# A change to a kernel

A Trainium2 kernel in raw Bass. Each change is traced through the code before it is run; then its result is given, and at the end why.

## The inputs

From the reference program:

~~~python
D_MODEL = 1024
BATCH = 1
SEQ = 256
DEPTH = 1
DEC_BATCH = 8
DEC_SEQ = 4
PAST_LEN = 2048
PAGE_SIZE = 128
HEAD_DIM = 64
N_ATT_HEADS = 12
ATT_WIDTH = N_ATT_HEADS * HEAD_DIM
CONV_GROUPS = 4
CONV_WIDTH = D_MODEL - ATT_WIDTH
CONV_K = 3
DILATION_PATTERNS = ((128, 1), (512, 4), (2048, 16))
WINDOW_MAX = max(w for w, _ in DILATION_PATTERNS)
Q_BLOCK = 128
ROPE_THETA = 10000.0
N_EXPERTS = 32
TOP_K = 4
D_FF = D_MODEL
SWIGLU_ALPHA = 1.702
SWIGLU_LIMIT = 7.0
MOE_BLOCK = 128
NORM_EPS = 1e-6
NEG_INF = -1e30
IN_PROJ_WIDTH = 3 * ATT_WIDTH + 3 * CONV_WIDTH
IN_SPLITS = (ATT_WIDTH, 2 * ATT_WIDTH, 3 * ATT_WIDTH,
             3 * ATT_WIDTH + CONV_WIDTH, 3 * ATT_WIDTH + 2 * CONV_WIDTH)
kernel_name = 'hybrid_dilated_attn_shortconv_moe_step'
_drawn_inputs = setup_inputs
def setup_inputs(seed: int = 0) -> dict:
    key = jax.random.key(seed)
    ks = jax.random.split(key, 32)
    f32 = jnp.float32
    wbuf = min(WINDOW_MAX, PAST_LEN)
    def nrm(k, shape, scale=1.0):
        return jax.random.normal(k, shape, f32) * scale
    L = DEPTH
    return {
        'x_prompt': nrm(ks[0], (BATCH, SEQ, D_MODEL)),
        'x_sample': nrm(ks[1], (DEC_BATCH, DEC_SEQ, D_MODEL)),
        'cache_k': nrm(ks[2], (L, DEC_BATCH, wbuf, N_ATT_HEADS, HEAD_DIM)),
        'cache_v': nrm(ks[3], (L, DEC_BATCH, wbuf, N_ATT_HEADS, HEAD_DIM)),
        'state_conv': nrm(ks[4], (L, DEC_BATCH, CONV_K - 1, CONV_WIDTH)),
        'c_prompt': nrm(ks[5], (BATCH, D_MODEL)),
        'c_sample': nrm(ks[6], (DEC_BATCH, D_MODEL)),
        'w_ada': nrm(ks[7], (L, D_MODEL, 6 * D_MODEL), D_MODEL ** -0.5),
        'b_ada': nrm(ks[8], (L, 6 * D_MODEL), 0.02),
        'g_norm_mix': 1.0 + nrm(ks[9], (L, D_MODEL), 0.02),
        'w_in': nrm(ks[10], (L, D_MODEL, IN_PROJ_WIDTH), D_MODEL ** -0.5),
        'conv_w': nrm(ks[11], (L, CONV_K, CONV_WIDTH), CONV_K ** -0.5),
        'g_attn_out': 1.0 + nrm(ks[12], (L, ATT_WIDTH), 0.02),
        'g_conv_out': 1.0 + nrm(ks[13], (L, CONV_WIDTH), 0.02),
        'w_out': nrm(ks[14], (L, D_MODEL, D_MODEL), D_MODEL ** -0.5),
        'g_norm_ffn': 1.0 + nrm(ks[15], (L, D_MODEL), 0.02),
        'w_router': nrm(ks[16], (L, D_MODEL, N_EXPERTS), D_MODEL ** -0.5),
        'b_router': nrm(ks[17], (L, N_EXPERTS), 0.01),
        'w_gate': nrm(ks[18], (L, N_EXPERTS, D_MODEL, D_FF), D_MODEL ** -0.5),
        'b_gate': nrm(ks[19], (L, N_EXPERTS, D_FF), 0.01),
        'w_up': nrm(ks[20], (L, N_EXPERTS, D_MODEL, D_FF), D_MODEL ** -0.5),
        'b_up': nrm(ks[21], (L, N_EXPERTS, D_FF), 0.01),
        'w_down': nrm(ks[22], (L, N_EXPERTS, D_FF, D_MODEL), D_FF ** -0.5),
        'b_down': nrm(ks[23], (L, N_EXPERTS, D_MODEL), 0.01),
        'g_final': 1.0 + nrm(ks[24], (D_MODEL,), 0.02),
    }
def setup_inputs(seed=0):
    import zlib
    import numpy as np
    out = dict(_drawn_inputs(seed))
    spreads = {}
    factors = {'g_conv_out': 3.043,
     'b_router': 4.713,
     'b_gate': 21.771,
     'b_up': 27.427,
     'b_down': 25.168,
     'g_final': 8.153,
     'g_attn_out': 3.022}
    for name, (base, spread) in spreads.items():
        noise = np.random.default_rng([zlib.crc32(name.encode()), seed]).standard_normal(out[name].shape)
        drawn = base * np.exp(spread * noise) if base else spread * noise
        out[name] = __import__('jax').numpy.asarray(drawn.astype(out[name].dtype))
    for name, factor in factors.items():
        out[name] = (out[name] * factor).astype(out[name].dtype)
    return out
~~~

## The kernel

This version passes the check below. Parts that the changes do not touch are left out, as marked.

~~~python
import math
from contextlib import ExitStack
import concourse.bass as bass
from concourse import mybir
F32 = mybir.dt.float32
I32 = mybir.dt.int32
U32 = mybir.dt.uint32
ALU = mybir.AluOpType
ACT = mybir.ActivationFunctionType
AX = mybir.AxisListType
ds = bass.ds
P = 128
D = 1024
KD = D // P
SEQ = 256
NSEQ = 8
TS = 4
NSAMP = NSEQ * TS
NT = SEQ + NSAMP
HEADS = 12
HD = 64
PAIRS = HEADS // 2
ATT = HEADS * HD
CONV = D - ATT
KA, KC = ATT // P, CONV // P
NIN = 3 * ATT + 3 * CONV
# ... lines 27 to 30 left out
NEG = -1e30
LIMIT = 7.0
ALPHA = 1.702
SCALE = HD ** -0.5
RECENT = 4
# ... lines 36 to 43 stand in the diff
IN_PIECES = NIN // 256
OUT_PIECES = D // 256
FRONT_PIECES = ADA_PIECES + IN_PIECES + OUT_PIECES
EXP_PIECES = 12
EARLY = 8
# ... lines 49 to 55 left out
def program(nc, x_prompt, x_sample, cache_k, cache_v, state_conv, c_prompt, c_sample,
# ... lines 57 to 61 left out
    with ctx:
        def sb(name, shape, dt=F32):
            return ctx.enter_context(nc.sbuf_tensor(name, shape, dt))
        def sem(name):
            return ctx.enter_context(nc.semaphore(name))
        ring = sb("ring", [P, SLOTS, PIECE])
        xT = sb("xT", [P, KD, NT])
        hT = sb("hT", [P, KD, NT])
        NA = (2 * CHUNKS * ATT) + 3 * 3 * ATT + KD * NT
        arena = sb("arena", [P, NA])
        def view(off, *shape):
            n = math.prod(shape)
            a = arena[:, off:off + n]
            if len(shape) == 2:
                a = a.rearrange("p (a b) -> p a b", b=shape[1])
            if len(shape) == 3:
                a = a.rearrange("p (a b c) -> p a b c", b=shape[1], c=shape[2])
            return a
        o_k, o_v = 0, CHUNKS * ATT
        o_z = 2 * CHUNKS * ATT
        o_s = o_z + 9 * ATT
        K = view(o_k, CHUNKS, ATT)
        V = view(o_v, CHUNKS, ATT)
        Z = view(o_z, 3, 3 * ATT)
        scratch = view(o_s, KD, NT)
        xtok = view(o_z, 3, D)
        crow = view(o_z + 3 * D, D)
        csig = view(o_v, D)
        vrows = view(o_z + 4 * D, P)
        srows = view(o_z + 4 * D + P, CONV)
        rstd = view(o_k, NT)
        rstd_c = view(o_k + NT, NT)
        rope1 = view(o_v, ATT)
        rope2 = view(o_v + ATT, ATT)
        BCU = view(o_s, 3 * KC, NT)
        CES = view(o_s + 3 * KC * NT, KC, NSEQ * 6)
        NCS = 2 + 2 * NSEQ
        CO = view(o_s + 3 * KC * NT + KC * NSEQ * 6, KC, NCS)
        COT = view(o_s + 3 * KC * NT + KC * NSEQ * 6 + KC * NCS, CONV)
# ... lines 101 to 108 stand in the diff
        ye = view(o, 3, D)
        brow = [view(o + D * b, D) for b in range(3)]
        o += 3 * D
        gate_rows, up_rows = view(o, D), view(o + D, D)
        o_y = o; o += 2 * D
# ... lines 114 to 143 left out
        xe = view(o_s, KD * NT)
        actT = hT[:, :, :].rearrange("p k n -> p (k n)")
        ytok = view(0, 3, D)
        ident = sb("ident", [P, P])
        ones = sb("ones", [P, P])
        vec = sb("vec", [P, 86])
        mods = sb("mods", [P, 48, 9])
        gs1 = sb("gs1", [P, KD, 9])
        gs2 = sb("gs2", [P, KD, 9])
# ... lines 153 to 163 stand in the diff
        ps = ctx.enter_context(nc.psum_tensor("ps", [P, 8, 512], F32))
        g_mix, g_ffn, g_fin = vec[:, 48:56], vec[:, 56:64], vec[:, 64:72]
        g_cat = vec[:, 72:80]
        taps = vec[:, 80:86]
        piece_in = [sem(f"piece_in{s}") for s in range(SLOTS)]
        pieces_used = sem("pieces_used")
        pe_passed = sem("pe_passed")
        in_rows = sem("in_rows")
        in_x = sem("in_x")
        in_tab = sem("in_tab")
        in_moe = sem("in_moe")
        k_in = [sem(f"k_in{c}") for c in range(CHUNKS)]
        v_in = sem("v_in")
        k_used = sem("k_used")
        v_used = sem("v_used")
        out_kv = sem("out_kv")
        out_end = sem("out_end")
        dve_step = sem("dve_step")
        (vec_T, vec_copied, x_T, x_copied, silu, c_T, c_copied, c_sig,
         ones_set, x_sq, cat_sq, x1_sq, x2_sq, x_ss, att_ss, conv_ss,
         x1_ss, x2_ss, x_std, att_std, conv_std, x1_std, x2_std, h_ready,
         rope_done, qk_samp_T, q_blocks_set, qk_T, qk_copied, conv_rows_T, conv_rows, conv_last,
# ... lines 186 to 189 left out
         bcu_made, bcu_copied, k_stored, conv_stored) = (sem(n) for n in (
            "vec_T", "vec_copied", "x_T", "x_copied", "silu", "c_T", "c_copied", "c_sig",
            "ones_set", "x_sq", "cat_sq", "x1_sq", "x2_sq", "x_ss", "att_ss", "conv_ss",
            "x1_ss", "x2_ss", "x_std", "att_std", "conv_std", "x1_std", "x2_std", "h_ready",
            "rope_done", "qk_samp_T", "q_blocks_set", "qk_T", "qk_copied", "conv_rows_T", "conv_rows", "conv_last",
            "conv_done", "p_scores_made", "p_masked", "p_max", "p_exped", "p_normed", "p_T", "p_T_copied",
            "p_out_made", "p_out_copied", "cat_ready", "x1_ready", "mix_made", "bias_T", "bias_copied", "h2_ready",
            "logits_made", "h2_T", "h2_copied", "selected", "places_made", "gates_T", "acc0_made", "counts_ready",
# ... lines 198 to 208 stand in the diff
        hot_T_made, hot_T_ready = sem("hot_T_made"), sem("hot_T_ready")
        gate_made, up_made, gate_copied, up_copied, gate_T, up_T = (sem(n) for n in (
            "gate_made", "up_made", "gate_copied", "up_copied", "gate_T", "up_T"))
        g_biased, g_clipped, g_sig, u_biased, u_clipped, glu, act_ready = (sem(n) for n in (
            "g_biased", "g_clipped", "g_sig", "u_biased", "u_clipped", "glu", "act_ready"))
        down_made, ye_ready = sem("down_made"), sem("ye_ready")
        comb_made, acc_ready = sem("comb_made"), sem("acc_ready")
        moe_zeros = sem("moe_zeros")
        counts = {}
        def step(ins, signal, by=1):
            ins.then_inc(signal, by)
            counts[signal.name] = counts.get(signal.name, 0) + by
            return counts[signal.name]
# ... lines 222 to 246 left out
        def bank_pair(b, w):
            return ps[:, b:b + 2, :].rearrange("p b c -> p (b c)")[:, 0:w]
        @block.sync
        def _(sp):
# ... lines 251 to 259 left out
            sp.dma_start(srows[0:2 * NSEQ, :], state_conv.rearrange("l b j c -> (l b j) c")).then_inc(in_rows, 16)
            sp.dma_start(ident[:, :], c_ident).then_inc(in_rows, 16)
            sp.dma_start(xtok[:, 0:2, :], x_prompt.rearrange("b (t p) d -> p (b t) d", p=P)).then_inc(in_x, 16)
            sp.dma_start(xtok[0:NSAMP, 2, :], x_sample.rearrange("b t d -> (b t) d")).then_inc(in_x, 16)
            for dst, src in ((rope[:, :, :, :], c_rope), (lcp[:, :], c_lcp), (lcs[:, :], c_lcs), (lcn[:, :, :], c_lcn)):
                sp.dma_start(dst, src).then_inc(in_tab, 16)
# ... lines 266 to 271 left out
            def load_k(s):
                for c in range(CHUNKS):
                    if (not isinstance(s, int) or s > 0) and c < RECENT:
                        sp.wait_ge(k_used, (s - 1) * CHUNKS + (c + 1 if c < RECENT - 1 else CHUNKS))
                    sp.dma_start(K[:, c, :], key_rows(cache_k, s, c)).then_inc(k_in[c], 16)
            def load_v(s):
                if not isinstance(s, int) or s > 0:
                    sp.wait_ge(v_used, s)
                for c in range(CHUNKS):
                    sp.dma_start(V[:, c, :], key_rows(cache_v, s, c)).then_inc(v_in, 16)
# ... lines 282 to 300 left out
            def expert_piece(e, j):
# ... lines 302 to 306 left out
                src = (w_gate, w_up, w_down)[j // 4][0, ds(e, 1), r:r + 256, :]
# ... lines 308 to 311 left out
            with sp.Fori(1, NSEQ) as s:
# ... lines 313 to 316 left out
            with sp.Fori(1, NEXP) as e:
# ... lines 318 to 320 left out
        def _(pool):
            pool.wait_ge(rope_done, 6)
            pool.wait_ge(z_copied, 27)
            zk, zv = Z[:, :, ATT:2 * ATT], Z[:, :, 2 * ATT:3 * ATT]
            pool.dma_start(k_prompt.rearrange("l b (t p) h e -> p (l b t) (h e)", p=P), zk[:, 0:2, :]).then_inc(k_stored, 16)
            pool.dma_start(k_sample.rearrange("l b t h e -> (l b t) (h e)"), zk[0:NSAMP, 2, :]).then_inc(k_stored, 16)
            pool.dma_start(v_prompt.rearrange("l b (t p) h e -> p (l b t) (h e)", p=P), zv[:, 0:2, :]).then_inc(out_kv, 16)
            pool.dma_start(v_sample.rearrange("l b t h e -> (l b t) (h e)"), zv[0:NSAMP, 2, :]).then_inc(out_kv, 16)
            pool.wait_ge(conv_rows, 1)
            pool.dma_start(conv_prompt.rearrange("l b j c -> (l b j) c"), COT[0:2, :]).then_inc(conv_stored, 16)
            pool.dma_start(conv_sample.rearrange("l b j c -> (l b j) c"), COT[2:NCS, :]).then_inc(conv_stored, 16)
# ... lines 332 to 338 stand in the diff
                             (brrow[0:1, :], b_router), (iota, c_iota), (tri, c_tri)):
                pool.dma_start(dst, src).then_inc(in_moe, 16)
            for t, (t0, tn) in enumerate(TOK_TILES):
                pool.wait_ge(y_copied, 2 * (t) + 2)
                dst = y_prompt[0, t0:t0 + P, :] if t < 2 else y_sample.rearrange("b t d -> (b t) d")
                pool.dma_start(dst, ytok[0:tn, t, :]).then_inc(out_end, 16)
            pool.wait_ge(out_end, 16 * 3)
        @block.tensor
        def _(te):
            tr = te.transpose
            def take_wait():
                te.sem_inc(pe_passed, 1)
            def mm(out, a, b, first, last):
                return te.matmul(out, a, b, start=first, stop=last)
            te.wait_ge(in_rows, 16 * 11)
            te.wait_ge(in_x, 32)
            tr(ps[:, 0, 0:86], vrows[0:86, :], ident[0:86, 0:86])
            for c in range(KC):
                last = tr(ps[:, 0, 96 + 16 * c:112 + 16 * c], srows[0:16, c * P:(c + 1) * P], ident[0:16, 0:16])
            step(last, vec_T)
# ... lines 359 to 416 left out
            for hp in range(PAIRS):
                b = 7 if hp % 2 == 0 else 0
                if hp == 1:
                    te.wait_ge(q_blocks_set, 1)
                if hp >= 2:
                    te.wait_ge(qk_copied, hp - 2 + 1)
                for i in range(4):
                    src = Z[:, i % 2, (i // 2) * ATT + hp * P:(i // 2) * ATT + (hp + 1) * P]
# ... lines 425 to 427 left out
            te.wait_ge(qk_copied, PAIRS - 1 + 1)
# ... lines 429 to 431 left out
            def p_scores(h):
                hp, a = h // 2, HD * (h % 2)
# ... lines 434 to 443 left out
            for h in range(HEADS):
                if h + 1 < HEADS:
                    p_scores(h + 1)
                hp, a = h // 2, HD * (h % 2)
# ... lines 448 to 450 left out
                for i in range(3):
                    last = tr(ps[:, 3 + h % 2, i * P:(i + 1) * P], pP[h % 2][:, i * P:(i + 1) * P], ident[:, :])
                step(last, p_T)
# ... lines 454 to 456 left out
                ob = 5 + h % 2
                v0 = 2 * ATT + h * HD
                mm(ps[a:a + HD, ob, 0:P], Z[:, 0, v0:v0 + HD], pPT[h % 2][:, 0:P], True, True)
                for i in range(2):
                    last = mm(ps[a:a + HD, ob, P:2 * P], Z[:, i, v0:v0 + HD],
# ... lines 462 to 537 stand in the diff
            te.wait_ge(cat_ready, KD)
            for c in range(KD):
                n = ADA_PIECES + IN_PIECES + c // 2
                arrived(te, n)
                w = slot_w(n)
# ... lines 543 to 545 left out
                for k in range(KD):
                    last = mm(ps[:, b, 0:NT], w[:, k, (c % 2) * P:(c % 2 + 1) * P], hT[:, k, :], k == 0, k == KD - 1)
                last.then_inc(pieces_used if c % 2 else mix_made, 1)
            te.wait_ge(in_moe, 16 * 7)
            for j in range(2):
                for k in range(KD):
                    last = tr(ps[:, 0, j * 256 + k * 32:j * 256 + (k + 1) * 32], brow[j][0:NEXP, k * P:(k + 1) * P],
                              ident[0:NEXP, 0:NEXP])
            step(last, bias_T)
# ... lines 555 to 605 left out
            def tokens_by_weights(e, x, pieces, b, m, wait_pieces, made, by, wait_x=None):
                w = KD * m
                for k in range(KD):
# ... lines 609 to 614 left out
                    for half in range(parts(m)):
                        wc = min(w, 512)
                        for q in range(P // m):
                            c0 = q * w + half * 512
# ... lines 619 to 679 left out
            def expert(e, first, last):
                n = count(e)
                by_width(te, n, lambda N: gate_up(e, N))
                if not last:
                    n1 = count(e + 1)
                    if not first:
                        te.wait_ge(hot_T_ready, UNITS * e)
                        take_wait()
                    by_width(te, n1, lambda N: gather(e + 1, N))
                by_width(te, n, lambda N: rows_T(e, N, len(slot_tiles(N)) - 1))
                if not last:
                    te.wait_ge(xe_ready, KD * e + 2 * KD)
                    take_wait()
                if not first:
# ... lines 694 to 696 left out
                    take_wait()
                by_width(te, n, lambda N: (hot_T(e, N), down(e, N)))
            expert(0, True, False)
            with te.Fori(1, NEXP - 1) as e:
# ... lines 701 to 706 left out
            for t, (t0, tn) in enumerate(TOK_TILES):
                for j in range(2):
                    for k in range(4):
                        last = tr(ps[0:tn, 1 + 2 * t + j, k * P:(k + 1) * P], hT[:, 4 * j + k, t0:t0 + tn], ident[:, :])
                    step(last, y_T)
        @block.vector
        def _(ve):
            def go(ins, signal=dve_step):
                ve.wait_ge(signal, step(ins, signal))
            def TT(out, a, b, op):
# ... lines 717 to 723 stand in the diff
            go(ve.tensor_copy(cst[:, :], ps[:, 0, 96:128]), vec_copied)
            ve.wait_ge(c_sig, 1)
            go(TT(crow[0:9, :], crow[0:9, :], csig[0:9, :], ALU.mult), silu)
            ve.wait_ge(c_T, 1)
            go(ve.tensor_copy(cT[:, :, :], ps[:, 1, 0:128].rearrange("p (k c) -> p k c", c=16)[:, :, 0:9]), c_copied)
            def recip(r, std):
                ve.wait_ge(std, 1)
                go(ve.reciprocal(r, r))
# ... lines 732 to 735 left out
            go(TT(hT[:, :, :], xT[:, :, :], bc_k(rstd), ALU.mult))
# ... lines 737 to 739 left out
            for gs, g, f in ((gs1, g_mix, 8), (gs2, g_ffn, 32)):
                go(ve.scalar_tensor_tensor(gs[:, :, :], mods[:, f:f + 8, :], 1.0,
                                           g.unsqueeze(2).to_broadcast([P, KD, 9]), ALU.add, ALU.mult))
            def samp(t):
                return t[:, :, SEQ:NT].rearrange("p k (s t) -> p k s t", t=TS)
            def per_seq(m):
                return m.unsqueeze(3).to_broadcast([P, KD, NSEQ, TS])
            def modulate(gs, f, name):
                for k in range(KD):
                    go(ve.tensor_scalar(hT[:, k, 0:SEQ], hT[:, k, 0:SEQ], gs[:, k, 0:1], mods[:, f + k, 0:1],
                                        ALU.mult, ALU.add))
                go(TT(samp(hT), samp(hT), per_seq(gs[:, :, 1:9]), ALU.mult))
                go(TT(samp(hT), samp(hT), per_seq(mods[:, f:f + 8, 1:9]), ALU.add), name)
            modulate(gs1, 0, h_ready)
            ve.wait_ge(in_tab, 16 * 4)
            for part in range(2):
                ve.wait_ge(z_copied, 3 * (3 * part + 2) + 3)
                for t, (t0, tn) in enumerate(TOK_TILES):
                    x = Z[0:tn, t, part * ATT:(part + 1) * ATT].rearrange("p (h e) -> p h e", e=HD)
                    r1 = rope1[0:tn, :].rearrange("p (h e) -> p h e", e=HD)
                    r2 = rope2[0:tn, :].rearrange("p (h e) -> p h e", e=HD)
                    H = HD // 2
                    def table(i, e0, n):
                        return rope[0:tn, t, i, e0:e0 + n].unsqueeze(1).to_broadcast([tn, HEADS, n])
                    go(TT(r1, x, table(0, 0, HD), ALU.mult))
                    go(TT(r2[:, :, 0:H], x[:, :, H:HD], table(1, 0, H), ALU.mult))
# ... lines 766 to 774 stand in the diff
            go(TT(ces[:, :, :, 2:6], samp(BCU[:, 2:4, :]), samp(BCU[:, 4:6, :]), ALU.mult))
            go(TT(BCU[:, 4:6, 0:SEQ], BCU[:, 2:4, 0:SEQ], BCU[:, 4:6, 0:SEQ], ALU.mult))
            go(ve.tensor_copy(CO[:, :, 0:2], BCU[:, 4:6, SEQ - 2:SEQ]))
            go(ve.tensor_copy(CO[:, :, 2:NCS].rearrange("p c (s j) -> p c s j", j=2), ces[:, :, :, 4:6]), conv_last)
            for c in range(KC):
                w = [taps[:, KC * j + c:KC * j + c + 1] for j in range(3)]
                y, cu = hT[:, KA + c, 0:SEQ], BCU[:, 4 + c, 0:SEQ]
                go(ve.tensor_scalar(y, cu, w[2], None, ALU.mult))
                for j in (1, 0):
                    d = 2 - j
                    go(ve.scalar_tensor_tensor(y[:, d:SEQ], cu[:, 0:SEQ - d], w[j], y[:, d:SEQ], ALU.mult, ALU.add))
                y = hT[:, KA + c, SEQ:NT].rearrange("p (s t) -> p s t", t=TS)
                go(ve.tensor_scalar(y, ces[:, c, :, 2:6], w[2], None, ALU.mult))
                for j in (1, 0):
                    go(ve.scalar_tensor_tensor(y, ces[:, c, :, j:j + 4], w[j], y, ALU.mult, ALU.add))
            go(TT(hT[:, KA:KD, :], hT[:, KA:KD, :], BCU[:, 0:2, :], ALU.mult), conv_done)
            blocks = ((0, 128), (128, 256))
            def p_mask(h):
# ... lines 793 to 796 left out
                go(ve.scalar_tensor_tensor(b, ps[:, 1 + h % 2, 0:384], SCALE, lcp[:, :], ALU.mult, ALU.add), p_masked)
                for i, (c0, cn) in enumerate(blocks):
                    go(ve.tensor_reduce(stat[:, 4 * (h % 2) + i:4 * (h % 2) + i + 1], b[:, c0:c0 + cn], AX.X, ALU.max,
                                        negate=True), p_max)
            def p_norm(h):
                b, s = pP[h % 2], stat[:, 4 * (h % 2) + 2:4 * (h % 2) + 4]
                ve.wait_ge(p_exped, 2 * (h) + 2)
                go(ve.reciprocal(s, s))
                for i, (c0, cn) in enumerate(blocks):
                    go(ve.tensor_scalar(b[:, c0:c0 + cn], b[:, c0:c0 + cn], s[:, i:i + 1], None, ALU.mult), p_normed)
            p_mask(0)
            for h in range(HEADS):
                if h + 1 < HEADS:
# ... lines 810 to 854 stand in the diff
            recip(rstd_c, conv_std)
            for k in range(KD):
                go(ve.scalar_tensor_tensor(hT[:, k, :], hT[:, k, :], g_cat[:, k:k + 1],
                                           rstd if k < KA else rstd_c, ALU.mult, ALU.mult), cat_ready)
            def residual(k, src, f, name):
                go(ve.scalar_tensor_tensor(xT[:, k, 0:SEQ], src[:, 0:SEQ], mods[:, f + k, 0:1], xT[:, k, 0:SEQ],
                                           ALU.mult, ALU.add))
                t = tmp32
                go(TT(t.rearrange("p (s t) -> p s t", t=TS), src[:, SEQ:NT].rearrange("p (s t) -> p s t", t=TS),
                      mods[:, f + k, 1:9].unsqueeze(2).to_broadcast([P, NSEQ, TS]), ALU.mult))
                go(TT(xT[:, k, SEQ:NT], xT[:, k, SEQ:NT], t, ALU.add), name)
            tmp32 = gs1[:, 0:4, :].rearrange("p a b -> p (a b)")[:, 0:NSAMP]
# ... lines 867 to 916 left out
            def one_hot_gated(e, N):
                for i, (s0, m) in enumerate(slot_tiles(N)):
# ... lines 919 to 927 left out
                    TT(hg, hg, one(G, e).to_broadcast([P, 3, P]), ALU.mult).then_inc(onehot_g, unit(N))
            def copy_up(e, N, i):
                m = slot_tiles(N)[i][1]
                ve.wait_ge(up_made, UNITS * e + unit(N) * (i + 1))
                ve.tensor_copy(up_rows[:, 0:KD * m], bank_pair(2, KD * m)).then_inc(up_copied, unit(N))
            def swiglu(e, N, i):
# ... lines 934 to 939 left out
                def bias(t, p):
                    t = one(t[:, 4 * p:4 * p + 4, :] if nq == 1 else t, e)
                    return t.rearrange("p (q c) o -> p c q o", q=nq).to_broadcast([P, w // P, nq, m])
                for p in range(parts(m)):
# ... lines 944 to 947 left out
                    TT(r(tg[:, 0:w]), r(ps[:, p, 0:w]), bias(bgT, p), ALU.add).then_inc(g_biased, by)
# ... lines 949 to 951 left out
                    TT(r(tu[:, 0:w]), r(ps[:, 2 + p, 0:w]), bias(buT, p), ALU.add).then_inc(u_biased, by)
# ... lines 953 to 955 left out
                    TT(sg[:, 0:w], sg[:, 0:w], tg[:, 0:w], ALU.mult).then_inc(glu, by)
# ... lines 957 to 992 left out
        def _(se):
            def go(ins, signal):
                se.wait_ge(signal, step(ins, signal))
            def copy(out, in_, signal):
                return step(se.copy(out, in_), signal)
# ... lines 998 to 1027 left out
            for hp in range(PAIRS):
                se.wait_ge(qk_T, hp + 1)
                b = 7 if hp % 2 == 0 else 0
                dst = Z[:, 0:2, :].rearrange("p t (i c) -> p i t c", i=3)[:, 0:2, :, hp * P:(hp + 1) * P]
                copy(dst, ps[:, b, :].rearrange("p (i t c) -> p i t c", i=2, t=2), qk_copied)
            se.wait_ge(conv_rows_T, 1)
            copy(COT[0:NCS, :], ps[0:NCS, 0, 0:CONV], conv_rows)
            blocks = ((0, 128), (128, 256))
            def p_exp(h):
                b = pP[h % 2]
                se.wait_ge(p_max, 2 * (h) + 2)
                for i, (c0, cn) in enumerate(blocks):
                    s = 4 * (h % 2)
                    step(se.activation(b[:, c0:c0 + cn], b[:, c0:c0 + cn], ACT.Exp, bias=stat[:, s + i:s + i + 1],
                                          accum_out=stat[:, s + 2 + i:s + 3 + i]), p_exped)
            p_exp(0)
            for h in range(HEADS):
                if h + 1 < HEADS:
                    p_exp(h + 1)
                hp, a = h // 2, HD * (h % 2)
                se.wait_ge(p_T, h + 1)
# ... lines 1049 to 1086 stand in the diff
            se.wait_ge(x1_ready, KD - 1 + 1)
            squares(xT, x1_sq)
            std(rstd2, 1, D, x1_ss, x1_std)
            se.wait_ge(moe_zeros, 1)
            for i in range(6):
# ... lines 1092 to 1094 left out
                copy(h2tok[0:tn, t, j * 512:(j + 1) * 512], ps[0:tn, 3 + i % 4, :], h2_copied)
            for t, (t0, tn) in enumerate(TOK_TILES):
                se.wait_ge(gates_less_max, t + 1)
                step(se.activation(gates[0:tn, t, :], gates[0:tn, t, :], ACT.Exp, accum_out=gsum[0:tn, t:t + 1]), gates_exp)
            se.wait_ge(places_made, 1)
            copy(GT[0:NEXP, :], ps[0:NEXP, 1, 0:NT], gates_T)
            for c in range(KD):
                se.wait_ge(acc0_made, c + 1)
                copy(acc[:, c, :], ps[:, c % 2, 0:NT], acc_ready)
# ... lines 1104 to 1107 left out
            def copy_x(e, N):
                n = gather_width(N)
                per = 512 // n
                for g in range(0, KD, per):
                    se.wait_ge(gathered, KD * e + g + per)
                    se.copy(xe[:, g * n:(g + per) * n], ps[:, 6 + (g // per) % 2, 0:per * n]).then_inc(xe_ready, per)
            def copy_gate(e, N, i):
                m = slot_tiles(N)[i][1]
                se.wait_ge(gate_made, UNITS * e + unit(N) * (i + 1))
                se.copy(gate_rows[:, 0:KD * m], bank_pair(0, KD * m)).then_inc(gate_copied, unit(N))
# ... lines 1118 to 1124 left out
            def copy_hot(e, N):
                for i, (s0, m) in enumerate(slot_tiles(N)):
                    se.wait_ge(hot_T_made, UNITS * e + unit(N) * (i + 1))
                    for q in range(P // m):
                        r = slice(q * m, (q + 1) * m)
                        se.copy(bd_tile(m, i)[r, q, :], ps[r, 6 + i % 2, 0:NT]).then_inc(hot_T_ready, unit(N) * m // P)
            def copy_y(e, N):
                for i, (s0, m) in enumerate(slot_tiles(N)):
                    se.wait_ge(down_made, UNITS * e + unit(N) * (i + 1))
                    se.copy(ye[:, i, 0:KD * m], bank_pair(4, KD * m)).then_inc(ye_ready, unit(N))
# ... lines 1135 to 1162 left out
_OUTS = [(1, SEQ, D), (NSEQ, TS, D), (1, 1, SEQ, HEADS, HD), (1, 1, SEQ, HEADS, HD), (1, 1, 2, CONV),
         (1, NSEQ, TS, HEADS, HD), (1, NSEQ, TS, HEADS, HD), (1, NSEQ, 2, CONV)]
def constants():
    import numpy as np
    def log_count(dist):
        n = sum(((dist >= 0) & (dist <= w) & (dist % d == 0)).astype(np.int64) for w, d in ((128, 1), (512, 4), (2048, 16)))
        return np.where(n > 0, np.log(np.maximum(n, 1)), NEG).astype(np.float32)
    out = {"c_ident": np.eye(P, dtype=np.float32),
           "c_tri": np.triu(np.ones((P, P), np.float32), 1),
           "c_iota": np.broadcast_to(np.arange(NT, dtype=np.float32), (P, NT))}
    half = HD // 2
    inv = np.float32(10000.0) ** (-np.arange(half, dtype=np.float32) / np.float32(half))
    rope = np.zeros((P, 3, 2, HD), np.float32)
    for t in range(3):
        pos = P * t + np.arange(P) if t < 2 else PAST + np.arange(P) % TS
        ang = pos.astype(np.float32)[:, None] * inv[None, :]
        cos, sin = np.cos(ang), np.sin(ang)
        rope[:, t, 0] = np.concatenate([cos, cos], 1)
        rope[:, t, 1] = np.concatenate([-sin, sin], 1)
# ... lines 1182 to 1193 stand in the diff
    return out
def kernel(**inputs):
    import numpy as np
    import concourse.bacc as bacc
    from concourse.bass_utils import run_bass_kernel_spmd
    nc = bacc.Bacc("TRN2", target_bir_lowering=False, num_devices=1)
    arrays, args = {}, []
    for name, a in [(n, inputs[n]) for n in _INS] + list(constants().items()):
        a = np.ascontiguousarray(a)
# ... lines 1203 to 1209 left out
~~~

## The check

Each version is built for the chip and then run in the instruction-level simulator with its race detector on. The run must end, and the outputs must be finite and agree with the reference within bounds. A version can fail by a data race, a semaphore race, a deadlock, NaN or inf, wrong values, a read of memory that it has not written, or a refusal by the build. The simulator fills memory that was never written with NaN and refuses most reads of bytes that still belong to an earlier tile.

## Change 1, to the kernel above

~~~diff
--- before.py
+++ after.py
@@ -36,8 +36,10 @@
 CHUNKS = RECENT + (PAST - 512) // 16 * 4 // P
 KEYS = CHUNKS * P
 NEWCHUNK = CHUNKS
-ROWS = HEADS * TS
-COLS = PAIRS * 8
+SETS = 4
+HPS = HEADS // SETS
+QR = HPS * TS
+HALF_D = CHUNKS - 2
 SLOTS = 12
 PIECE = KD * 256
 ADA_PIECES = 6 * D // 256
@@ -101,8 +103,11 @@
         pP = [view(o_s + 384 * b, 384) for b in range(2)]
         pPT = [view(o_s + 768 + 384 * b, 384) for b in range(2)]
         KT = [view(o_s + ATT * b, PAIRS, P) for b in range(2)]
-        ST = view(o_s + 2 * ATT, CHUNKS + 1, COLS)
         sP = view(o_z + 2 * 3 * ATT, KEYS + NSAMP)
+        PT = view(o_z, CHUNKS + 1, P)
+        qb = view(o_z + (CHUNKS + 1) * P, 8, 32)
+        o_sb = view(o_z + (CHUNKS + 1) * P + 256, HPS * HD)
+        qb_all = view(o_z + 3 * ATT, NSEQ, 8 * QR)
         o = 0
         h2tok = view(o, 3, D); o += 3 * D
         acc = view(o, KD, NT); o += KD * NT
@@ -153,11 +158,10 @@
         cT = sb("cT", [P, KD, 9])
         rope = sb("rope", [P, 3, 2, HD])
         lcp = sb("lcp", [P, 384])
-        lcs = sb("lcs", [ROWS, KEYS])
-        lcn = sb("lcn", [ROWS, NSEQ, NSAMP])
-        qblk = sb("qblk", [P, PAIRS, NSEQ, 8])
+        lcs = sb("lcs", [P, KEYS])
+        lcn = sb("lcn", [P, NSEQ, NSAMP])
+        qTs = sb("qTs", [P, PAIRS, NSAMP])
         kTs = sb("kTs", [P, PAIRS, NSAMP])
-        PT = sb("PT", [P, CHUNKS + 1, COLS])
         cst = sb("cst", [P, 2 * NSEQ * KC])
         stat = sb("stat", [P, 16])
         eps = sb("eps", [P, 1])
@@ -198,11 +202,10 @@
             "gates_less_max", "gates_exp", "x2_ready", "y_ready", "y_T", "y_copied", "z_made", "z_copied",
             "bcu_made", "bcu_copied", "k_stored", "conv_stored"))
         kt_copied_a, kt_copied_d = sem("kt_copied_a"), sem("kt_copied_d")
-        st_made, st_copied = sem("st_made"), sem("st_copied")
-        s_made, s_masked, s_neg, s_exp, s_sum, s_ready = (sem(n) for n in (
-            "s_made", "s_masked", "s_neg", "s_exp", "s_sum", "s_ready"))
-        pt_made, pt_copied, o_copied = (sem(n) for n in (
-            "pt_made", "pt_copied", "o_copied"))
+        st_made, qb_zero, qb_made, qb_ready, s_made, s_masked, s_neg, s_exp, s_recip = (sem(n) for n in (
+            "st_made", "qb_zero", "qb_made", "qb_ready", "s_made", "s_masked", "s_neg", "s_exp", "s_recip"))
+        pt_made, pt_copied, o_scaled, o_T, o_copied = (sem(n) for n in (
+            "pt_made", "pt_copied", "o_scaled", "o_T", "o_copied"))
         onehot, onehot_g = sem("onehot"), sem("onehot_g")
         hot_copies = sem("hot_copies")
         gathered, xe_ready = sem("gathered"), sem("xe_ready")
@@ -332,7 +335,7 @@
             pool.wait_ge(k_stored, 16 * 2)
             pool.wait_ge(out_kv, 16 * 2)
             pool.wait_ge(conv_stored, 16 * 2)
-            pool.wait_ge(o_copied, 2 * NSEQ)
+            pool.wait_ge(o_copied, 2 * HPS * NSEQ)
             for dst, src in ((brow[0][0:NEXP, :], b_gate[0]), (brow[1][0:NEXP, :], b_up[0]),
                              (brow[2][0:NEXP, :], b_down[0]),
                              (wr, w_router[0].rearrange("(k p) e -> p k e", p=P)),
@@ -462,76 +465,93 @@
                               pPT[h % 2][:, (1 + i) * P:(2 + i) * P], i == 0, i == 1)
                 step(last, p_out_made)
             te.wait_ge(p_out_copied, HEADS)
-            te.wait_ge(conv_rows, 1)
-            te.wait_ge(q_blocks_set, 1)
             def keys_T(s, c):
                 te.wait_ge(k_in[c], 16 * (s + 1))
-                n = CHUNKS * s + c
-                if not isinstance(s, int) or n >= 2:
-                    te.wait_ge(kt_copied_a, n - 1)
-                    te.wait_ge(kt_copied_d, n - 1)
-                b = 2 * KB(c)
+                if c >= 2:
+                    te.wait_ge(kt_copied_a, CHUNKS * s + c - 1)
+                    if c >= 4:
+                        te.wait_ge(kt_copied_d, HALF_D * s + c - 3)
+                elif not isinstance(s, int) or s > 0:
+                    te.wait_ge(kt_copied_a, CHUNKS * s)
+                    te.wait_ge(kt_copied_d, HALF_D * s)
+                b = 2 * (c % 2)
                 for hp in range(PAIRS):
                     last = tr(ps[:, b + hp // 4, (hp % 4) * P:(hp % 4 + 1) * P], K[:, c, hp * P:(hp + 1) * P], ident[:, :])
                 last.then_inc(k_used, 1)
-            def KB(c):
-                return c % 2
-            def q_blocks(s, hp):
-                if isinstance(s, int):
-                    return qblk[:, hp, s, :]
-                return qblk[:, hp, ds(s, 1), :].rearrange("p o c -> p (o c)")
-            def front(s):
+            def scores_of(out, keys):
+                for o in range(2):
+                    for j in range(SETS):
+                        half, jp = divmod(j, 2)
+                        last = mm(out(j), qb[:, 2 * j + o, :], keys(3 * half + jp + o), o == 0, o == 1)
+                return last
+            def scores(s, c):
+                te.wait_ge(kt_copied_a, CHUNKS * s + c + 1)
+                if c >= 2:
+                    te.wait_ge(kt_copied_d, HALF_D * s + c - 1)
+                if c == 0:
+                    te.wait_ge(qb_ready, s + 1)
+                    if not isinstance(s, int) or s > 0:
+                        te.wait_ge(s_masked, 3 * s)
+                    take_wait()
+                b, c0 = 5 + c // 4, (c % 4) * P
+                scores_of(lambda j: ps[32 * j:32 * j + 32, b, c0:c0 + P],
+                          lambda hp: KT[c % 2][:, hp, :]).then_inc(st_made, 1)
+            def scores_new():
+                scores_of(lambda j: ps[32 * j:32 * j + 32, 6, 384:384 + NSAMP],
+                          lambda hp: kTs[:, hp, :]).then_inc(s_made, 1)
+            def probs_T(s):
+                te.wait_ge(s_exp, s + 1)
                 if not isinstance(s, int) or s > 0:
-                    te.wait_ge(st_copied, 2 * s)
-                    te.wait_ge(kt_copied_a, CHUNKS * s)
-                    te.wait_ge(kt_copied_d, CHUNKS * s)
-                for c in range(CHUNKS + 1):
-                    if c < CHUNKS:
-                        keys_T(s, c)
+                    te.wait_ge(o_copied, 2 * HPS * s)
+                take_wait()
+                for c in range(CHUNKS):
+                    tr(ps[:, 4 + 3 * (c // 4), (c % 4) * P:(c % 4 + 1) * P], sP[:, c * P:(c + 1) * P], ident[:, :])
+                tr(ps[0:NSAMP, 7, 384:512], sP[:, KEYS:KEYS + NSAMP], ident[:, :]).then_inc(pt_made, 1)
+            def values(s):
+                te.wait_ge(v_in, 16 * CHUNKS * (s + 1))
+                te.wait_ge(pt_copied, 3 * s + 3)
+                take_wait()
+                w = HPS * HD
+                for c in range(CHUNKS):
+                    for j in range(SETS):
+                        mm(ps[32 * j:32 * j + 32, 4, 0:w], PT[:, c, 32 * j:32 * j + 32],
+                           V[:, c, w * j:w * j + w], c == 0, False)
+                for j in range(SETS):
+                    last = mm(ps[32 * j:32 * j + 32, 4, 0:w], PT[0:NSAMP, CHUNKS, 32 * j:32 * j + 32],
+                              Z[0:NSAMP, 2, 2 * ATT + w * j:2 * ATT + w * j + w], False, True)
+                last.then_inc(v_used, 1)
+            def outputs_T(s):
+                te.wait_ge(o_scaled, s + 1)
+                take_wait()
+                for i in range(HPS):
+                    for a in range(2):
+                        last = mm(ps[a * HD:(a + 1) * HD, 7, i * P:(i + 1) * P], o_sb[:, i * HD:(i + 1) * HD],
+                                  ident[:, :], True, True)
+                last.then_inc(o_T, 1)
+            for c in range(CHUNKS):
+                keys_T(0, c)
+                if c >= 1:
+                    scores(0, c - 1)
+            scores(0, CHUNKS - 1)
+            scores_new()
+            def sequence(s):
+                for c in range(CHUNKS):
+                    keys_T(s + 1, c)
                     if c >= 1:
-                        n = CHUNKS * s + c
-                        te.wait_ge(kt_copied_a, n)
-                        te.wait_ge(kt_copied_d, n)
-                        for hp in range(PAIRS):
-                            last = mm(ps[:, 4, (c - 1) * COLS + 8 * hp:(c - 1) * COLS + 8 * hp + 8],
-                                      KT[KB(c - 1)][:, hp, :], q_blocks(s, hp), True, True)
-                        last.then_inc(st_made, 1)
-                for hp in range(PAIRS):
-                    last = mm(ps[0:NSAMP, 4, CHUNKS * COLS + 8 * hp:CHUNKS * COLS + 8 * hp + 8],
-                              kTs[:, hp, :], q_blocks(s, hp), True, True)
-                last.then_inc(st_made, 1)
-                te.wait_ge(st_copied, 2 * s + 2)
-                if not isinstance(s, int) or s > 0:
-                    te.wait_ge(s_masked, 3 * s)
-                    take_wait()
-                for c in range(CHUNKS):
-                    tr(ps[0:ROWS, 5 + c // 4, (c % 4) * P:(c % 4 + 1) * P], ST[:, c, :], ident[:, :])
-                tr(ps[0:ROWS, 6, 384:416], ST[0:NSAMP, CHUNKS, :], ident[0:NSAMP, 0:NSAMP]).then_inc(s_made, 1)
-            def back(s):
-                te.wait_ge(s_ready, s + 1)
-                if not isinstance(s, int) or s > 0:
-                    te.wait_ge(o_copied, 2 * s)
-                    take_wait()
-                for c in range(CHUNKS):
-                    tr(ps[:, 7, c * COLS:(c + 1) * COLS], sP[0:ROWS, c * P:(c + 1) * P], ident[0:ROWS, 0:ROWS])
-                tr(ps[0:NSAMP, 7, CHUNKS * COLS:(CHUNKS + 1) * COLS], sP[0:ROWS, KEYS:KEYS + NSAMP],
-                   ident[0:ROWS, 0:ROWS]).then_inc(pt_made, 1)
-                te.wait_ge(v_in, 16 * CHUNKS * (s + 1))
-                te.wait_ge(pt_copied, 2 * s + 2)
-                for hp in range(PAIRS):
-                    out = ps[:, 7, 384 + 8 * hp:384 + 8 * hp + 8]
-                    for c in range(CHUNKS):
-                        mm(out, V[:, c, hp * P:(hp + 1) * P], PT[:, c, 8 * hp:8 * hp + 8], c == 0, False)
-                    last = mm(out, Z[0:NSAMP, 2, 2 * ATT + hp * P:2 * ATT + (hp + 1) * P],
-                              PT[0:NSAMP, CHUNKS, 8 * hp:8 * hp + 8], False, True)
-                last.then_inc(v_used, 1)
-            front(0)
-            front(1)
-            back(0)
+                        scores(s + 1, c - 1)
+                    if c == 3:
+                        probs_T(s)
+                    if c == 4:
+                        values(s)
+                scores(s + 1, CHUNKS - 1)
+                scores_new()
+                outputs_T(s)
+            sequence(0)
             with te.Fori(1, NSEQ - 1) as s:
-                front(s + 1)
-                back(s)
-            back(NSEQ - 1)
+                sequence(s)
+            probs_T(NSEQ - 1)
+            values(NSEQ - 1)
+            outputs_T(NSEQ - 1)
             te.wait_ge(cat_sq, KD // 2)
             sumsq(scratch, range(KA), 0, att_ss)
             sumsq(scratch, range(KA, KD), 1, conv_ss)
@@ -717,7 +737,6 @@
                 return ve.tensor_tensor(out, a, b, op)
             go(ve.memset(ones[:, :], 1.0))
             go(ve.memset(eps[:, :], EPS), ones_set)
-            go(ve.memset(qblk[:, :, :, :], 0.0))
             ve.wait_ge(vec_T, 1)
             go(ve.tensor_copy(vec[:, :], ps[:, 0, 0:86]))
             ces = CES.rearrange("p c (s j) -> p c s j", j=6)
@@ -766,9 +785,7 @@
                     go(TT(r2[:, :, H:HD], x[:, :, 0:H], table(1, H, H), ALU.mult))
                     go(TT(x, r1, r2, ALU.add), rope_done)
             ve.wait_ge(qk_samp_T, 1)
-            q6 = ps[:, 0, 0:192].rearrange("p (h s t) -> p h s t", h=PAIRS, t=TS)
-            go(ve.tensor_copy(qblk[0:HD, :, :, 0:TS], q6[0:HD]))
-            go(ve.tensor_copy(qblk[HD:P, :, :, TS:2 * TS], q6[HD:P]))
+            go(ve.tensor_copy(qTs[:, :, :], ps[:, 0, 0:192].rearrange("p (h n) -> p h n", h=PAIRS)))
             go(ve.tensor_copy(kTs[:, :, :], ps[:, 0, 192:384].rearrange("p (h n) -> p h n", h=PAIRS)), q_blocks_set)
             ve.wait_ge(bcu_copied, 6)
             go(ve.tensor_copy(ces[:, :, :, 0:2], cst[:, :].rearrange("p (c s j) -> p c s j", c=KC, j=2)))
@@ -810,45 +827,64 @@
                     p_mask(h + 1)
                 p_norm(h)
             ve.wait_ge(p_out_made, HEADS - 1 + 1)
-            def v_front(s):
-                for c in range(CHUNKS):
-                    ve.wait_ge(k_used, CHUNKS * s + c + 1)
-                    if not isinstance(s, int) or CHUNKS * s + c >= 2:
-                        ve.wait_ge(st_made, st_before(s, c))
-                    ve.tensor_copy(KT[c % 2][:, 4:6, :], ps[:, 2 * (c % 2) + 1, 0:256].rearrange("p (h n) -> p h n", h=2)) \
-                        .then_inc(kt_copied_d, 1)
+            go(ve.memset(qb, 0.0), qb_zero)
+            go(ve.memset(qb_all, 0.0), qb_zero)
+            blocks_all = qb_all.rearrange("p s (b j o r) -> p s b (j o) r", b=2, j=2, o=2)
+            for jp in range(2):
+                for i in range(HPS):
+                    lp, a = divmod(3 * jp + i, 2)
+                    r = slice(a * HD, (a + 1) * HD)
+                    q = qTs[r, :, :].rearrange("p (b k) (s t) -> p b k s t", b=2, t=TS)[:, :, lp, :, :]
+                    step(ve.tensor_copy(blocks_all[r, :, :, 2 * jp + lp - jp, TS * i:TS * i + TS],
+                                        q.rearrange("p b s t -> p s b t")), qb_made)
+            def v_keys(s, c):
+                ve.wait_ge(k_used, CHUNKS * s + c + 1)
+                ve.tensor_copy(KT[c % 2][:, 0:4, :], ps[:, 2 * (c % 2), :].rearrange("p (h n) -> p h n", h=4)) \
+                    .then_inc(kt_copied_d, 1)
+            def v_mask(s):
                 ve.wait_ge(s_made, s + 1)
                 if not isinstance(s, int) or s > 0:
                     ve.wait_ge(pt_made, s)
-                n = s if isinstance(s, int) else ds(s, 1)
                 new = lcn[:, s, :] if isinstance(s, int) else lcn[:, ds(s, 1), :].rearrange("p o n -> p (o n)")
-                for dst, src, tab in ((sP[0:ROWS, 0:512], ps[0:ROWS, 5, :], lcs[:, 0:512]),
-                                      (sP[0:ROWS, 512:KEYS], ps[0:ROWS, 6, 0:KEYS - 512], lcs[:, 512:KEYS]),
-                                      (sP[0:ROWS, KEYS:KEYS + NSAMP], ps[0:ROWS, 6, 384:416], new)):
+                for dst, src, tab in ((sP[:, 0:512], ps[:, 5, :], lcs[:, 0:512]),
+                                      (sP[:, 512:KEYS], ps[:, 6, 0:KEYS - 512], lcs[:, 512:KEYS]),
+                                      (sP[:, KEYS:KEYS + NSAMP], ps[:, 6, 384:416], new)):
                     ve.scalar_tensor_tensor(dst, src, SCALE, tab, ALU.mult, ALU.add).then_inc(s_masked, 1)
                 ve.wait_ge(s_masked, 3 * s + 3)
-                ve.tensor_reduce(stat[0:ROWS, 8:9], sP[0:ROWS, :], AX.X, ALU.max, negate=True).then_inc(s_neg, 1)
-            def st_before(s, c):
-                return (CHUNKS + 1) * s + c - 1 if c >= 2 else (CHUNKS + 1) * s
-            def v_norm(s):
+                ve.tensor_reduce(stat[:, 8:9], sP, AX.X, ALU.max, negate=True).then_inc(s_neg, 1)
+            def v_scale(s):
                 ve.wait_ge(s_exp, s + 1)
-                ve.reciprocal(stat[0:ROWS, 10:11], stat[0:ROWS, 9:10]).then_inc(s_sum, 1)
-                ve.wait_ge(s_sum, s + 1)
-                ve.tensor_scalar(sP[0:ROWS, :], sP[0:ROWS, :], stat[0:ROWS, 10:11], None, ALU.mult).then_inc(s_ready, 1)
-            def v_back(s):
+                ve.reciprocal(stat[:, 10:11], stat[:, 9:10]).then_inc(s_recip, 1)
+                ve.wait_ge(s_recip, s + 1)
                 ve.wait_ge(v_used, s + 1)
-                o = ps[:, 7, 384:432].rearrange("p (h a t) -> p h a t", h=PAIRS, a=2)
-                c = slice(SEQ + 4 * s, SEQ + 4 * s + 4) if isinstance(s, int) else ds(4 * s + SEQ, 4)
-                for a in range(2):
-                    ve.tensor_copy(hT[a * HD:(a + 1) * HD, 0:PAIRS, c], o[a * HD:(a + 1) * HD, :, a, :]).then_inc(o_copied, 1)
-            v_front(0)
-            v_norm(0)
-            with ve.Fori(0, NSEQ - 1) as s:
-                v_front(s + 1)
-                v_norm(s + 1)
-                v_back(s)
-            v_back(NSEQ - 1)
-            ve.wait_ge(o_copied, 2 * NSEQ)
+                ve.tensor_scalar(o_sb, ps[:, 4, 0:HPS * HD], stat[:, 10:11], None, ALU.mult).then_inc(o_scaled, 1)
+            def v_outputs(s):
+                ve.wait_ge(o_T, s + 1)
+                n = slice(SEQ + 4 * s, SEQ + 4 * s + 4) if isinstance(s, int) else ds(4 * s + SEQ, 4)
+                for jp in range(2):
+                    for i in range(HPS):
+                        lp, a = divmod(3 * jp + i, 2)
+                        r = slice(a * HD, (a + 1) * HD)
+                        src = ps[r, 7, i * P:(i + 1) * P].rearrange("p (b j r) -> p b j r", b=2, j=2)
+                        dst = hT[r, 0:PAIRS, n].rearrange("p (b k) t -> p b k t", b=2)
+                        ve.tensor_copy(dst[:, :, lp, :], src[:, :, jp, TS * i:TS * i + TS]).then_inc(o_copied, 1)
+            for c in range(2, CHUNKS):
+                v_keys(0, c)
+            def sequence(s):
+                v_mask(s)
+                for c in range(2, CHUNKS):
+                    v_keys(s + 1, c)
+                    if c == 4:
+                        v_scale(s)
+                v_outputs(s)
+            sequence(0)
+            with ve.Fori(1, NSEQ - 1) as s:
+                sequence(s)
+            v_mask(NSEQ - 1)
+            v_scale(NSEQ - 1)
+            v_outputs(NSEQ - 1)
+            ve.wait_ge(o_copied, 2 * HPS * NSEQ)
+            ve.wait_ge(out_kv, 16 * 2)
             go(ve.memset(bd_all, 0.0))
             go(ve.memset(h2tok[:, 2, :], 0.0), moe_zeros)
             recip(rstd, att_std)
@@ -1049,38 +1085,49 @@
                 copy(pPT[h % 2], ps[:, 3 + h % 2, 0:384], p_T_copied)
                 se.wait_ge(p_out_made, h + 1)
                 copy(hT[a:a + HD, hp, 0:SEQ], ps[a:a + HD, 5 + h % 2, 0:SEQ], p_out_copied)
-            def st_before(s, c):
-                return (CHUNKS + 1) * s + c - 1 if c >= 2 else (CHUNKS + 1) * s
-            def a_front(s):
-                for c in range(CHUNKS):
-                    se.wait_ge(k_used, CHUNKS * s + c + 1)
-                    if not isinstance(s, int) or CHUNKS * s + c >= 2:
-                        se.wait_ge(st_made, st_before(s, c))
-                    se.copy(KT[c % 2][:, 0:4, :], ps[:, 2 * (c % 2), :].rearrange("p (h n) -> p h n", h=4)) \
-                        .then_inc(kt_copied_a, 1)
-                se.wait_ge(st_made, (CHUNKS + 1) * s + CHUNKS + 1)
+            def a_q_blocks(s):
+                if isinstance(s, int):
+                    src = qb_all[:, s, :]
+                else:
+                    src = qb_all[:, ds(s, 1), :].rearrange("p o n -> p (o n)")
                 if not isinstance(s, int) or s > 0:
                     se.wait_ge(s_made, s)
-                se.copy(ST[:, 0:CHUNKS, :], ps[:, 4, 0:CHUNKS * COLS].rearrange("p (c n) -> p c n", n=COLS)) \
-                    .then_inc(st_copied, 1)
-                se.copy(ST[0:NSAMP, CHUNKS, :], ps[0:NSAMP, 4, CHUNKS * COLS:(CHUNKS + 1) * COLS]).then_inc(st_copied, 1)
+                se.copy(qb[:, :, 0:QR], src.rearrange("p (g r) -> p g r", r=QR)).then_inc(qb_ready, 1)
+            def a_keys(s, c):
+                se.wait_ge(k_used, CHUNKS * s + c + 1)
+                b = 2 * (c % 2)
+                if c < 2:
+                    se.copy(KT[c % 2], bank_pair(b, ATT).rearrange("p (h n) -> p h n", n=P)).then_inc(kt_copied_a, 1)
+                else:
+                    se.copy(KT[c % 2][:, 4:6, :], ps[:, b + 1, 0:256].rearrange("p (h n) -> p h n", h=2)) \
+                        .then_inc(kt_copied_a, 1)
             def a_exp(s):
                 se.wait_ge(s_neg, s + 1)
-                se.activation(sP[0:ROWS, :], sP[0:ROWS, :], ACT.Exp, bias=stat[0:ROWS, 8:9],
-                              accum_out=stat[0:ROWS, 9:10]).then_inc(s_exp, 1)
-            def a_back(s):
+                se.activation(sP, sP, ACT.Exp, bias=stat[:, 8:9], accum_out=stat[:, 9:10]).then_inc(s_exp, 1)
+            def a_probs(s):
                 se.wait_ge(pt_made, s + 1)
-                se.copy(PT[:, 0:CHUNKS, :], ps[:, 7, 0:CHUNKS * COLS].rearrange("p (c n) -> p c n", n=COLS)).then_inc(pt_copied, 1)
-                se.copy(PT[0:NSAMP, CHUNKS, :], ps[0:NSAMP, 7, CHUNKS * COLS:(CHUNKS + 1) * COLS]).then_inc(pt_copied, 1)
-            se.wait_ge(conv_stored, 16 * 2)
-            a_front(0)
-            a_exp(0)
-            with se.Fori(0, NSEQ - 1) as s:
-                a_front(s + 1)
-                a_back(s)
-                a_exp(s + 1)
-            a_back(NSEQ - 1)
-            se.wait_ge(o_copied, 2 * NSEQ)
+                se.copy(PT[:, 0:4, :], ps[:, 4, :].rearrange("p (c n) -> p c n", n=P)).then_inc(pt_copied, 1)
+                se.copy(PT[:, 4:CHUNKS, :], ps[:, 7, 0:384].rearrange("p (c n) -> p c n", n=P)).then_inc(pt_copied, 1)
+                se.copy(PT[0:NSAMP, CHUNKS, :], ps[0:NSAMP, 7, 384:512]).then_inc(pt_copied, 1)
+            se.wait_ge(qb_zero, 2)
+            se.wait_ge(qb_made, 2 * HPS)
+            a_q_blocks(0)
+            for c in range(CHUNKS):
+                a_keys(0, c)
+            def sequence(s):
+                a_q_blocks(s + 1)
+                for c in range(CHUNKS):
+                    a_keys(s + 1, c)
+                    if c == 1:
+                        a_exp(s)
+                    if c == 3:
+                        a_probs(s)
+            sequence(0)
+            with se.Fori(1, NSEQ - 1) as s:
+                sequence(s)
+            a_exp(NSEQ - 1)
+            a_probs(NSEQ - 1)
+            se.wait_ge(o_copied, 2 * HPS * NSEQ)
             squares(hT, cat_sq)
             std(rstd, 0, ATT, att_ss, att_std)
             std(rstd_c, 1, CONV, conv_ss, conv_std)
@@ -1182,12 +1229,12 @@
     out["c_rope"] = rope
     q, k = np.arange(P)[:, None], np.arange(P)[None, :]
     out["c_lcp"] = np.concatenate([log_count(q - k), log_count(q + P - k), log_count(q - k)], 1)
-    t = np.arange(ROWS)[:, None] % TS
+    t = np.arange(P)[:, None] % TS
     p = np.arange(P)
     key = [PAST - 512 + c * P + p for c in range(RECENT)] + \
           [((c * P + p) // 4) * 16 + p % 4 for c in range(CHUNKS - RECENT)]
     out["c_lcs"] = log_count(PAST + t - np.concatenate(key)[None, :])
-    new = np.full((ROWS, NSEQ, NSAMP), NEG, np.float32)
+    new = np.full((P, NSEQ, NSAMP), NEG, np.float32)
     for s in range(NSEQ):
         new[:, s, TS * s:TS * s + TS] = log_count(t - np.arange(TS)[None, :])
     out["c_lcn"] = new
~~~

### Trace

1. Diff inventory.
- Constants: ROWS and COLS go; SETS=4, HPS=3, QR=12, HALF_D=CHUNKS-2 arrive.
- Arena: ST goes. PT, qb, o_sb and qb_all become views over Z.
- SBUF: lcs and lcn grow to 128 rows, qTs is added, qblk and the old PT go.
- Semaphores: st_copied, s_sum and s_ready go; the qb_*, s_recip, o_scaled and o_T names come.
- Pool: its o_copied wait becomes 48.
- Tensor: the sample loop is rewritten on banks 0-3 (keys), 5/6 (scores), 4/7 (probabilities, outputs), and its conv_rows and q_blocks_set waits go.
- Vector: new q blocks, masks, scaling and output copies, plus an out_kv wait.
- Scalar: new copies; its `se.wait_ge(conv_stored, 16 * 2)` goes.
- Host tables grow to 128 rows.

2. Sizes. CHUNKS=4+96*4//128=7, KEYS=896, HALF_D=5. o_z=10752, o_s=17664, arena end 19968. Relative to o_z, PT is 0..1024, qb 1024..1280, o_sb 1280..1472 and qb_all 2304..3072. These lie in the q/k columns of Z tiles 0 and 1. The v columns start at 1536 and 3840, so they survive. sP is 4608..5536, below sample v at 6144. SBUF shrinks: 3072 bytes go and 768 come per partition.

3. Do the new Z views destroy live prompt q/k? Vector clears qb and qb_all after `p_out_made` reaches 12. Tensor completes matmuls in order, so all prompt score reads have ended. PT is first written after pt_made. This is ordered.

4. Are the q blocks right? For jp=0, `divmod(3*jp+i, 2)` gives (0,0),(0,1),(1,0) with o=0,0,1. For jp=1 it gives (1,1),(2,0),(2,1) with o=0,1,1. scores_of reads pair 3*half+jp+o, which gives pairs 0,1 / 1,2 / 3,4 / 4,5 for the four sets. All twelve heads match. Columns 12..31 of qb stay zero, so padding rows are finite. The mask uses row % 4, and each set starts at a multiple of 32.

5. Matmul groups: the four sets write partitions 0, 32, 64 and 96. The Trainium skill's PSUM page makes the start clear per bank and quadrant, and clears bits rather than data. In scores, each column group finishes its two matmuls before the next start in its quadrant. In values, each quadrant has one start at c=0. In outputs_T every matmul is complete alone. Nothing loses a partial sum.

6. Key buffers: for c=2, tensor waits for kt_copied_a of chunk 0, which scalar copied whole. For c=4 it waits d>=5s+1, which is chunk 2. For c=0 of the next sequence it waits 7s and 5s. Can KT be overwritten early? `k_used` for chunk c follows scores(c-2) in tensor order, so the readers have ended. The two engines read different banks for c>=2.

7. Scores and softmax, s=0, 3, 7: v_mask waits s_made 1, 4, 8. scores(s,0) waits s_masked 3s before reusing banks 5 and 6. v_mask(s) waits pt_made s before overwriting sP. s_exp follows s_neg. stat 9 is read by the reciprocal before vector can signal the next s_neg. qb is rewritten only after s_made of its previous user. These close.

8. Banks 4 and 7: probs_T(s) waits o_copied 6s; scalar's three copies make pt_copied 3s+3; values then reuses bank 4; v_scale waits v_used; outputs_T waits o_scaled before writing bank 7. o_sb is not rewritten until v_used of the next sequence, which follows outputs_T in tensor order. v_outputs reads row 32*(2b+jp)+4i+t of the transpose, matching head 3j+i. Six increments each give 48 at the end.

9. Deadlock? In sequence 0, scalar does chunks 0 and 1, then exp(0), which needs vector's mask of 0, already runnable after s_made=1. Tensor's probs_T comes after scores(1,2). Scalar does probs after chunk 3. Values comes after keys 4. Vector does v_scale after v_keys 4, and key chunk 5 needs only chunk 3. No cycle appears; trips 1..6 and the tail repeat this. The loading loop body is left out.

10. Removed tensor waits: q_blocks_set is already awaited at hp==1. conv_rows is signalled by scalar before its p_out_copied copies, and scalar is a strict FIFO; tensor awaits all 12. Covered.

11. Removed scalar wait on conv_stored. What did it protect? COT lies at o_s+1728+96+36=o_s+1860 to o_s+2116. Old ST was o_s+1536..1920, so it overlapped COT, and that need is gone. KT reaches only o_s+1536. Is there any later writer? `scratch = view(o_s, KD, NT)` spans o_s..o_s+2304. Scalar runs `squares(hT, cat_sq)`, and tensor then does `sumsq(scratch, range(KA, KD), 1, conv_ss)`. Blocks k=6 (1728..2016) and k=7 (2016..2304) land on COT, in partitions 0..17, which the stores read. The body of squares is left out, but scratch is what its signal releases.

12. Does another line order the stores before that write? Pool starts them with `.then_inc(conv_stored, 16)` after conv_rows, which orders only their start. Pool's own conv_stored wait leads to in_moe loads, awaited by tensor only after cat_ready. Before squares, scalar waits `o_copied` 48, which comes from vector, tensor and the key and value loads; none of the printed lines there waits for conv_stored. The added `ve.wait_ge(out_kv, 16 * 2)` is another semaphore, sits on vector and comes after o_copied. The skill's DMA page gives the completion semaphore as the ordering, and none remains here. The stores probably finish much earlier in time, yet nothing orders them.

13. Remaining overlaps: sP covers sample k columns 768..928, read by the k_sample store. The in-place `qk_copied` write over prompt k needs the same k_stored wait, which would sit in left-out lines; the change does not touch it. The out_kv wait covers the v stores before the bd_all clear.

14. Weighing: the arithmetic, banks and handshakes of the new loop hold. The one open fault is scalar's write of scratch over COT while the convolution-state stores are unordered reads, since their only wait on that engine was deleted. It does not depend on the schedule for a detector that checks ordering. A wait in left-out lines could still close it. The forecast is a data race.

Verdict before the run: it fails with a data race (chance of passing: 36 in 100).

### Result

The version failed with a data race.

~~~text
RaceCondition: Single-core race (core 0)
WRITE(arena) without proper synchronization with prior op READ(arena) that updates conv_stored to 16, but this WRITE only waited on conv_stored >= 0. The prior op is SDMA packets on SWDGE queue 0 (qPoolDynamic) engines 0,1 (#4 on engine 0).
Prior Instruction I-301 :  PL DMACopy wait:S[conv_rows]>=1 out=[dt.float32@out_4_set:[[256, 2], [1, 256]]] in=[dt.float32@arena_set+19524:[[19968, 2], [1, 256]]] queue=qPoolDynamic mode=Copy oob_is_err=True cce_op=AluOpType.bypass single_packet=False ant_dge_precooked=False  update:S[conv_stored]+=16
Current Instruction I-8802 : ACT Activation out=[dt.float32@arena_set+19392:[[19968, 128], [1, 576]]] in=[dt.float32@hT_set+1728:[[2304, 128], [1, 576]], 0, 1, 0] func=ActivationFunctionType.Square  update:S[cat_sq]++1
~~~

## Trying a fix

Steps 11 and 12 found this fault. I-301 is Pool's two-row prompt store reading COT at 19524 = o_s+1860; I-8802 is the scalar engine's Square, writing scratch blocks 6 and 7 from 19392 = o_s+1728. The deleted scalar `conv_stored` wait must return, before the sample copies whose signals vector also inherits.

~~~diff
--- before.py
+++ after.py
@@ -1110,4 +1110,5 @@
                 se.copy(PT[:, 4:CHUNKS, :], ps[:, 7, 0:384].rearrange("p (c n) -> p c n", n=P)).then_inc(pt_copied, 1)
                 se.copy(PT[0:NSAMP, CHUNKS, :], ps[0:NSAMP, 7, 384:512]).then_inc(pt_copied, 1)
+            se.wait_ge(conv_stored, 16 * 2)
             se.wait_ge(qb_zero, 2)
             se.wait_ge(qb_made, 2 * HPS)
~~~

The full count of 32 covers both stores, and `squares(hT, cat_sq)` follows on the same engine. Through the key copies and `o_copied`, vector's later memset of `bd_all` is ordered too. Pool needs only `conv_rows` and earlier signals for these stores, so no cycle arises, and no space is added. The remaining risk is a second fault hidden in the rewritten loop or left-out lines, such as the reused Z views; its handshakes trace clean, so a pass is more likely. Chance of passing: 78 in 100.

The patched version passed the check.

The patched version passed, which confirms that waiting for `conv_stored` at 32 removes the reported race; it was not run on a chip. The fault is cured, with more order than the write needs: ScalarE's q-block, key and probability copies now also wait for the stores. That gives up their overlap, one part of the change. A wait directly before `squares(hT, cat_sq)` would be a narrower place for the reported write. Where `bd_all` lies is not printed, so the printed lines do not show whether VectorE's memset of it needs the wait too.

## Why change 1 failed

The rule that decides is the one on the Trainium skill's DMA page: a DMA's accesses are known to be over from its full completion count, not from its start. Before the change, ScalarE's wait for both stores, placed ahead of its sample-loop work, also stood ahead of `squares(hT, cat_sq)` and so protected COT there.

A chip has the same missing order, so a late store could send out squared values; the sample loop between makes that improbable in time.

The trace in hindsight. The forecast was right. Steps 11 and 12 decided it, and both hold: the message shows the write in `squares` that step 11 assumed from a left-out body, and no left-out wait closed the gap that step 12 found. Steps 9, 11 and 13 leaned on left-out lines. The patched version, differing by one wait, settles the doubts over the loop's semaphores, banks and head mapping for the simulator only.

To carry over. When a rewrite removes a buffer and the wait that guarded it, list every later write to the bytes the awaited DMA reads, by that engine or by an engine that its signals order behind the wait, since the same wait may have protected a different view of the arena. Where the awaited DMA writes, list the later reads as well.
